# A change to a kernel

A Trainium2 kernel in raw Bass. Each change is traced through the code before it is run; then its result is given, and at the end why.

## The inputs

From the reference program:

~~~python
D_MODEL = 1024
BATCH = 1
SEQ = 1024
DEPTH = 1
CONV_DIM = D_MODEL
CONV_KERNEL = 31
POOL_DIM = D_MODEL
POOL_WINDOWS = (2, 4, 8, 16)
N_POOL_GROUPS = len(POOL_WINDOWS)
POOL_GROUP_DIM = POOL_DIM // N_POOL_GROUPS
POOL_OUT_GROUP_DIM = D_MODEL // N_POOL_GROUPS
D_FF = 2816
FFN_KERNEL = 3
IN_COLS = 2 * CONV_DIM + POOL_DIM + 2 * D_MODEL
EPS = 1e-6
kernel_name = "hybrid_gated_conformer_pool_block"
_drawn_inputs = setup_inputs
def setup_inputs(seed: int = 0) -> dict:
    key = jax.random.key(seed)
    ks = jax.random.split(key, 20)
    f32 = jnp.float32
    nrm = lambda k, shape: jax.random.normal(k, shape, f32)
    L, D = DEPTH, D_MODEL
    return {
        "x": nrm(ks[0], (BATCH, SEQ, D)),
        "w_in": nrm(ks[1], (L, D, IN_COLS)) * D ** -0.5,
        "b_in": nrm(ks[2], (L, IN_COLS)) * 0.02,
        "conv_dw_w": nrm(ks[3], (L, CONV_KERNEL, CONV_DIM)) * CONV_KERNEL ** -0.5,
        "conv_dw_b": nrm(ks[4], (L, CONV_DIM)) * 0.02,
        "conv_ln_g": 1.0 + 0.05 * nrm(ks[5], (L, CONV_DIM)),
        "conv_ln_b": 0.02 * nrm(ks[6], (L, CONV_DIM)),
        "conv_w_out": nrm(ks[7], (L, CONV_DIM, D)) * CONV_DIM ** -0.5,
        "pool_w": nrm(ks[8], (L, N_POOL_GROUPS, POOL_GROUP_DIM, POOL_OUT_GROUP_DIM)) * POOL_GROUP_DIM ** -0.5,
        "pool_scale": 1.0 + 0.05 * nrm(ks[9], (L, D)),
        "mix_w_out": nrm(ks[10], (L, D, D)) * D ** -0.5,
        "norm_mix": 1.0 + 0.05 * nrm(ks[11], (L, D)),
        "ffn_w_up": nrm(ks[12], (L, D, 2 * D_FF)) * D ** -0.5,
        "ffn_dw_w": nrm(ks[13], (L, FFN_KERNEL, 2 * D_FF)) * FFN_KERNEL ** -0.5,
        "ffn_dw_b": nrm(ks[14], (L, 2 * D_FF)) * 0.02,
        "ffn_w_down": nrm(ks[15], (L, D_FF, D)) * D_FF ** -0.5,
        "norm_ffn": 1.0 + 0.05 * nrm(ks[16], (L, D)),
        "norm_final": 1.0 + 0.05 * nrm(ks[17], (D,)),
    }
def setup_inputs(seed=0):
    import zlib
    import numpy as np
    out = dict(_drawn_inputs(seed))
    spreads = {}
    factors = {'b_in': 6.445,
     'conv_dw_b': 4.413,
     'conv_ln_g': 2.858,
     'conv_ln_b': 8.0,
     'ffn_dw_b': 4.066,
     'pool_scale': 3.492,
     'norm_ffn': 2.711}
    for name, (base, spread) in spreads.items():
        noise = np.random.default_rng([zlib.crc32(name.encode()), seed]).standard_normal(out[name].shape)
        drawn = base * np.exp(spread * noise) if base else spread * noise
        out[name] = __import__('jax').numpy.asarray(drawn.astype(out[name].dtype))
    for name, factor in factors.items():
        out[name] = (out[name] * factor).astype(out[name].dtype)
    return out
~~~

## The kernel

This version passes the check below. Parts that the changes do not touch are left out, as marked.

~~~python
EPS = 1e-6
P = 128
SEQ = 1024
HALF = SEQ // 2
PARTS = 4
PART = SEQ // PARTS
DM = 1024
KT = DM // P
TAPS = 31
PAD = TAPS - 1
WINDOWS = (2, 4, 8, 16)
NG = len(WINDOWS)
WPAD = max(WINDOWS)
D_FF = 2816
FT = D_FF // P
CH = 8 * P
CHUNK_PAIRS = 2
STEPS = FT // CHUNK_PAIRS
_cols = {}
_n = 0
for _name, _w in (("norm_mix", KT), ("b_in", 5 * KT), ("conv_w", KT * TAPS), ("conv_b", KT), ("ln_g", KT),
                  ("ln_b", KT), ("scale", KT), ("norm_ffn", KT), ("norm_final", KT),
# ... lines 23 to 25 left out
NPAR = _n
START = tuple((x[0], int(x[1])) for x in (
# ... lines 28 to 30 left out
def in_order():
    return list(START) + [(k, c) for c in range(PAIR0, KT) for k in "ab"]
CHUNK, TURN = {}, {}
# ... lines 34 to 38 left out
N_PAIRS, T_PAIRS = CHUNK["a", PAIR0] - 2 * PAIR0, TURN["a", PAIR0] - 2 * PAIR0
N_OUT = 5 * KT
N_MIX = N_OUT + KT
N_FFN = N_MIX + KT
UPC = 2 * CHUNK_PAIRS
DNC = 2
NCHUNKS = N_FFN + STEPS * (UPC + DNC)
BESIDE = {2: ["glu0"], 4: ["w0", "w1"], 5: ["glu1"], 8: ["lo0", "cs0"], 9: ["glu2"], 12: ["lo1", "cs1", "w2"],
# ... lines 47 to 50 left out
def build(nc, xT, wstream, pool_w, params, outT):
# ... lines 52 to 55 left out
    ACT = mybir.ActivationFunctionType
    ALU = mybir.AluOpType
    MEAN_AT = 5
    SUMMED1 = 4
    FINAL = ((0, HALF), (HALF, HALF + PART), (HALF + PART, SEQ))
    LAST_SQUARES = 2
    STATS_AT = {1: 4, 2: 4}
    BY_POOL = 2
    ctx = ExitStack()
    with ctx:
        def sb(name, cols, dt=f32):
            return ctx.enter_context(nc.sbuf_tensor(name, [P, cols], dt))
        def two_views(name_f32, name_f32r, cols):
            with nc.sbuf_tensor(name_f32, [P, cols], f32) as plain:
                pass
            return plain, sb(name_f32r, cols, f32r)
        def sem(name):
            return ctx.enter_context(nc.semaphore(name))
        def sems(*names):
            return [sem(n) for n in names]
        TS = KT * SEQ
        h_hi, h_lo = sb("h_hi", TS, f32r), sb("h_lo", TS, f32r)
        res = sb("res", TS)
        cv, cv_r = two_views("cv", "cv_r", TS)
        ga, ga_r = two_views("ga", "ga_r", TS)
        raw = sb("raw", 2 * CH)
        w_hi, w_lo = sb("w_hi", 2 * CH, f32r), sb("w_lo", 2 * CH, f32r)
        GLW = PAD + SEQ + 2
        tmp = sb("tmp", 2 * GLW + 2 * SEQ + WPAD)
        par = sb("par", NPAR)
        ones, ident = sb("ones", P), sb("ident", P)
        eps = sb("eps", 1)
        small = sb("small", 64)
        mean_w = sb("mean_w", P)
        ps = ctx.enter_context(nc.psum_tensor("ps", [P, 4 * SEQ], f32))
        def slot(n, a=0, b=SEQ):
            return ps[:, n * SEQ + a:n * SEQ + b]
        def bank(n, a=0, b=HALF):
            return ps[:, n * HALF + a:n * HALF + b]
        def tile(t, i, a=0, b=SEQ):
            return t[:, bass.ds(i * SEQ + a, b - a)]
        def span(h):
            return h * HALF, (h + 1) * HALF
        def part(p):
            return p * PART, (p + 1) * PART
        def par1(name, i):
            return par[:, bass.ds(i + _cols[name], 1)]
        csum = tmp[:, 2 * GLW:2 * GLW + SEQ]
        sgb = tmp[:, 2 * GLW + SEQ:2 * GLW + 2 * SEQ]
        def glu(c, a, n=SEQ):
            return tmp[:, bass.ds((c % 2) * GLW + a, n)]
        sq = [tmp[:, i * GLW:i * GLW + SEQ] for i in range(2)]
        acc_a = [tmp[:, i * SEQ:(i + 1) * SEQ] for i in range(2)]
        acc_b = [tmp[:, (2 + i) * SEQ:(3 + i) * SEQ] for i in range(2)]
        diag = tmp[:, 0:SEQ]
        nt = [tmp[:, 2 * GLW + i * HALF:2 * GLW + (i + 1) * HALF] for i in range(4)]
        n1_sq = [[t[:, i * PART:(i + 1) * PART] for i in range(KT)] for t in (tmp, cv)]
        n1_nt = [[cv[:, i * PART:(i + 1) * PART] for i in range(n, n + 4)] for n in (8, 12)]
        n1_diag = [cv[:, i * PART:(i + 1) * PART] for i in range(16, 16 + PARTS)]
        nf_sq = [tmp[:, i * HALF:(i + 1) * HALF] for i in range(3)]
        nf_sum = [tmp[:, (3 + i) * HALF:(4 + i) * HALF] for i in range(2)]
        nf_diag = [tmp[:, a + 5 * HALF:b + 5 * HALF] for a, b in FINAL]
        nf_scale = tmp[:, 7 * HALF:7 * HALF + PART]
        def nf_square(f, m):
            return nf_sq[(f * KT + m) % 3][:, 0:FINAL[f][1] - FINAL[f][0]]
        XW = WPAD + SEQ
        px = [cv[:, 6 * SEQ:6 * SEQ + XW], ga[:, 6 * SEQ:6 * SEQ + XW]]
        pst = [tmp[:, 2 * GLW + SEQ:2 * GLW + SEQ + XW], res[:, 6 * SEQ:6 * SEQ + XW]]
        pw_raw = res[:, 4 * SEQ:6 * SEQ]
        pp_hi = [ga_r[:, i * SEQ:(i + 1) * SEQ] for i in range(2)]
        pp_lo = [ga_r[:, (2 + i) * SEQ:(3 + i) * SEQ] for i in range(2)]
        GW = 4 * P
        pw_hi = [ga_r[:, (4 + i) * SEQ:(4 + i) * SEQ + GW] for i in range(2)]
        pw_lo = [ga_r[:, (4 + i) * SEQ + GW:(4 + i) * SEQ + 2 * GW] for i in range(2)]
        gain_loaded, par_loaded, pw_loaded, out_stored = sems("gain_loaded", "par_loaded", "pw_loaded", "out_stored")
        xre_loaded = sem("xre_loaded")
        x_loaded = [[sem(f"x_loaded{p}{q}") for q in range(2 if p == 0 else 1)] for p in range(PARTS)]
        raw_loaded = [sem(f"raw_loaded{s}") for s in range(2)]
        split_go, w_hi_done, w_split, w_used = sems("split_go", "w_hi_done", "w_split", "w_used")
        consts, act_go, root_ready = sems("consts", "act_go", "root_ready")
        inverted = sem("inverted")
        s1_half, s1_out, pool_mm = sems("s1_half", "s1_out", "pool_mm")
        n1 = [{n: sem(f"n1_{p}_{n}") for n in ("sq_a", "var", "std", "diag", "bc", "val", "hi", "lo_v") + extra}
              for p, extra in enumerate((("sum", "sq_v"), ("sum",)) + (PARTS - 2) * (("sum", "lo_p"),))]
        pads, sums, pw_hi_done, pw_lo_done, p_mean, p_hi, p_lo = sems(
            "pads", "sums", "pw_hi_done", "pw_lo_done", "p_mean", "p_hi", "p_lo")
        val_out, glu_done, conv_tap, conv_last, cv_done, cs_done, gb_done = sems(
            "val_out", "glu_done", "conv_tap", "conv_last", "cv_done", "cs_done", "gb_done")
        ln = {n: sem("ln_" + n) for n in ("mean", "d", "sq", "sum", "var", "std", "diag", "bc", "n", "z")}
        z_hi, z_lo = sems("z_hi", "z_lo")
        co_a, co_m, co_hi, co_lo = sems("co_a", "co_m", "co_hi", "co_lo")
        x1_done, mix_half = sems("x1_done", "mix_half")
        n2_sq, n2_sum = sems("n2_sq", "n2_sum")
        n2 = [{n: sem(f"n2_{h}_{n}") for n in ("var", "std", "diag", "bc", "val", "hi", "lo_v", "lo_p")} for h in range(2)]
        f_acca, f_accb, f_ca1, f_ca, f_cb1, f_cb, f_gelu, f_g, f_hi, f_lo, dn_mm, dn_ev = sems(
            "f_acca", "f_accb", "f_ca1", "f_ca", "f_cb1", "f_cb", "f_gelu", "f_g", "f_hi", "f_lo", "dn_mm", "dn_ev")
        x2_mm, x2_done, last_gain, last_scale, last_out = sems("x2_mm", "x2_done", "last_gain", "last_scale", "last_out")
        nf = [{n: sem(f"nf_{h}_{n}") for n in ("sq", "sum", "var", "std", "diag", "bc", "out")} for h in range(len(FINAL))]
        block = ctx.enter_context(nc.Block())
        def wait(eng, s, v):
            if not (isinstance(v, int) and v <= 0):
                eng.wait_ge(s, v)
        def out_of(turn):
            return 2 * turn + 2
# ... lines 160 to 162 left out
            def load_x(p):
                n, (a, b) = len(x_loaded[p]), part(p)
                for q in range(n):
                    k = slice(KT // n * q, KT // n * (q + 1))
                    sp.dma_start(x_s[:, k, a:b], x_d[:, k, a:b]).then_inc(x_loaded[p][q], 16)
            def load_weights(s):
                sp.dma_start(raw[:, s * CH:(s + 1) * CH], wstream[s * P:(s + 1) * P, :]).then_inc(raw_loaded[s], 16)
# ... lines 170 to 183 left out
            def store(f, k0, k1, done, n):
                a, b = FINAL[f]
                sp.wait_ge(done, n)
                sp.dma_start(o_d[:, k0:k1, a:b], x_s[:, k0:k1, a:b]).then_inc(out_stored, 16)
# ... lines 188 to 195 left out
        def _(pool):
# ... lines 197 to 203 left out
            def split(n, s, i):
                pool.wait_ge(raw_loaded[s], 16 * (i + 1))
                wait(pool, w_used, n - 1)
                pool.sem_inc(split_go, 1)
                r, hi, lo = (t[:, s * CH:(s + 1) * CH] for t in (raw, w_hi, w_lo))
                pool.tensor_scalar(hi, r, 1.0, 0.0, ALU.mult, ALU.add).then_inc(w_hi_done, 1)
                pool.wait_ge(w_hi_done, n + 1)
                pool.tensor_tensor(lo, r, hi.bitcast(f32), ALU.subtract).then_inc(w_split, 1)
            def beside(what, i):
# ... lines 213 to 218 left out
                if what == "cs":
                    pool.wait_ge(cv_done, i + 1)
                    wait(pool, cs_done, i)
                    pool.tensor_tensor(csum, csum, tile(cv, i), ALU.add).then_inc(cs_done, 1)
                if what == "gb":
                    pool.wait_ge(s1_out, out_of(TURN["b", i]))
# ... lines 225 to 237 left out
            LOOSE = max(BESIDE) // 2 + 1
            for n in range(2):
                split(n, n, 0)
            def low_halves(z, a, b, bufs):
                for k in range(1, KT, 2):
                    pool.wait_ge(z["hi"], k + 1)
                    pool.tensor_tensor(tile(h_lo, k, a, b), bufs[k % 4], tile(h_hi, k, a, b).bitcast(f32),
                                       ALU.subtract).then_inc(z["lo_p"], 1)
# ... lines 246 to 257 left out
            def splits(i0, i1):
                with pool.Fori(i0, i1) as i:
                    for s in range(2):
                        split(2 * i + s, s, i)
            splits(LOOSE, N_FFN // 2 + 1)
            for h in range(2):
                low_halves(n2[h], *span(h), nt)
            splits(N_FFN // 2 + 1, NCHUNKS // 2)
            for f in range(len(FINAL)):
                n = FINAL[f][1] - FINAL[f][0]
                total = nf_sum[f % 2][:, 0:n]
                for m in range(1, KT - (LAST_SQUARES if f == 2 else 0)):
# ... lines 270 to 272 left out
                    elif f == 2:
                        pool.wait_ge(nf[0]["var"], 1)
                    pool.tensor_tensor(total, nf_square(f, 0) if m == 1 else total, nf_square(f, m), ALU.add).then_inc(nf[f]["sum"], 1)
            for f in (1, 2):
                pool.wait_ge(nf[f]["sq"], KT)
                last = [tile(res, k, *FINAL[f]) for k in range(KT - BY_POOL, KT)]
                for j in range(BY_POOL):
                    pool.tensor_scalar(last[j], last[j], par1("norm_final", KT - BY_POOL + j), None, ALU.mult).then_inc(last_gain, 1)
                pool.wait_ge(last_scale, f)
                for j in range(BY_POOL):
# ... lines 283 to 285 left out
        def _(act):
            def deviation(z, std, var, n=HALF // P):
                act.wait_ge(z["var"], 1)
                act.activation(small[:, std:std + n], var[:, 0:n], ACT.Sqrt, bias=eps[:, :]).then_inc(z["std"], 1)
            def root_table():
                act.activation(small[:, 63:64], eps[:, :], ACT.Sqrt).then_inc(root_ready, 1)
            def square1(p, k):
                act.wait_ge(x_loaded[p][k * len(x_loaded[p]) // KT], 16)
                act.activation(n1_sq[p % 2][k], tile(res, k, *part(p)), ACT.Square).then_inc(n1[p]["sq_a"], 1)
# ... lines 295 to 312 left out
            def hold(i):
                if not isinstance(i, int):
                    act.sem_inc(act_go, 1)
# ... lines 316 to 319 left out
            def read_out(turn, second, second_val, out_ap, func, **kw):
                for h in range(2):
                    act.wait_ge(*((s1_half, turn + 1) if h == 0 else (second, second_val)))
                    hold(turn)
                    act.activation(out_ap[:, h * HALF:(h + 1) * HALF], slot(1, *span(h)), func, **kw).then_inc(s1_out, 1)
            def value(c, n):
                act.wait_ge(w_used, n + 1)
                if c == 0:
                    act.wait_ge(pads, 3)
                wait(act, cv_done, c - 1)
                act.activation(glu(c, PAD), slot(0), ACT.Identity, bias=par1("b_in", c)).then_inc(val_out, 1)
            def gate(c, turn, n):
                if c == 6:
                    act.wait_ge(p_lo, 2 * NG)
                read_out(turn, w_used, n + 1, tile(cv, c), ACT.Sigmoid, bias=par1("b_in", KT + c))
            def gate_a(c, turn, n):
                read_out(turn, w_used, n + 1, tile(ga, c), ACT.Sigmoid, bias=par1("b_in", 3 * KT + c))
            def gate_b(c, turn, n):
                wait(act, gb_done, c)
                if isinstance(c, int) and c == 0:
                    act.wait_ge(p_mean, 2 * NG)
                read_out(turn, w_used, n + 1, sgb, ACT.Sigmoid, bias=par1("b_in", 4 * KT + c))
            def pool_in(t, turn, n):
                wait(act, p_lo, 2 * (t // 2))
                read_out(turn, w_used, n + 1, px[t % 2][:, WPAD:], ACT.Identity, bias=par1("b_in", 2 * KT + t))
            def pool_hi(g):
                for j in range(2):
                    act.wait_ge(p_mean, 2 * g + j + 1)
                    wait(act, pool_mm, 2 * g)
                    act.activation(pp_hi[j], px[j][:, WPAD:], ACT.Copy).then_inc(p_hi, 1)
            def pool_out(g, turn):
                for m in range(2):
                    read_out(turn + m, pool_mm, 2 * g + m + 1, tile(res, 2 * g + m), ACT.Copy, scale=par1("scale", 2 * g + m))
# ... lines 353 to 363 left out
            def gate_pair(c):
                gate_a(c, 2 * c + T_PAIRS, 2 * c + N_PAIRS)
                gate_b(c, 2 * c + T_PAIRS + 1, 2 * c + N_PAIRS + 1)
            with act.Fori(PAIR0, MEAN_AT) as c:
                gate_pair(c)
            def ln_squares(c0, c1):
                for c in range(c0, c1):
                    act.wait_ge(ln["d"], c + 1)
                    wait(act, ln["sum"], c - 1)
                    act.activation(sq[c % 2], tile(cv, c), ACT.Square).then_inc(ln["sq"], 1)
# ... lines 374 to 378 left out
            def ln_silu(c0, c1):
                for c in range(c0, c1):
                    act.wait_ge(ln["n"], c + 1)
                    act.activation(tile(cv, c), tile(cv, c), ACT.Silu, bias=par1("ln_b", c), scale=par1("ln_g", c)).then_inc(ln["z"], 1)
# ... lines 383 to 390 left out
            for h in range(2):
                act.wait_ge(*((s1_half, turn + 1) if h == 0 else (w_used, N_OUT)))
                act.activation(sgb[:, h * HALF:(h + 1) * HALF], slot(1, *span(h)), ACT.Sigmoid,
                               bias=par1("b_in", 5 * KT - 1)).then_inc(s1_out, 1)
                for c in range(KT):
                    if h == 0:
                        act.wait_ge(ln["z"], c + 1)
                    act.activation(tile(h_hi, c, *span(h)), tile(cv, c, *span(h)), ACT.Copy).then_inc(z_hi, 1)
            act.wait_ge(z_lo, 2 * KT)
            xr = xT.rearrange("(k p) n -> p k n", p=P)
# ... lines 401 to 409 left out
            for k in range(KT - 1):
                act.wait_ge(x1_done, k + 1)
                wait(act, n2_sum, k - 1)
                act.activation(sq[k % 2], tile(res, k), ACT.Square).then_inc(n2_sq, 1)
            act.wait_ge(n2_sum, KT - 2)
            for h in range(2):
                act.wait_ge(x1_done, KT + h)
                act.activation(sq[(KT - 1) % 2][:, h * HALF:(h + 1) * HALF], tile(res, KT - 1, *span(h)),
                               ACT.Square).then_inc(n2_sq, 1)
            for h in range(2):
                deviation(n2[h], 32 + 8 * h, slot(3, *span(h)))
            for h in range(2):
                for k in range(KT):
                    act.wait_ge(n2[h]["val"], k + 1)
                    act.activation(tile(h_hi, k, *span(h)), nt[k % 4], ACT.Copy).then_inc(n2[h]["hi"], 1)
            def up(p, s, gs, n, dn_need):
                act.wait_ge(w_used, n + 1)
                wait(act, f_g, p - 1)
                act.activation(acc_a[s], slot(2 * s), ACT.Identity, bias=par1("ffn_b", p), scale=par1("ffn_w", p * 3 + 2)).then_inc(f_acca, 1)
                act.wait_ge(f_ca, p + 1)
                act.activation(acc_a[s], acc_a[s], ACT.Gelu_apprx_tanh).then_inc(f_gelu, 1)
                act.wait_ge(w_used, n + 2)
                wait(act, f_lo, p - 1)
                act.activation(acc_b[s], slot(2 * s + 1), ACT.Identity, bias=par1("ffn_b", p + FT), scale=par1("ffn_w", (p + FT) * 3 + 2)).then_inc(f_accb, 1)
                act.wait_ge(f_g, p + 1)
                if dn_need is not None:
                    act.wait_ge(w_used, dn_need)
                act.activation(tile(cv_r, gs), acc_b[s], ACT.Copy).then_inc(f_hi, 1)
            act.wait_ge(n2[1]["lo_v"], KT // 2)
            act.wait_ge(n2[1]["lo_p"], KT // 2)
            up(0, 0, 0, N_FFN, None)
            up(1, 1, 1, N_FFN + 2, None)
            def ffn(i):
                n = N_FFN + UPC + 12 * i
                for s in range(2):
                    up(4 * i + 2 + s, s, 2 + s, n + 2 * s, None if isinstance(i, int) else n)
                for s in range(2):
                    up(4 * i + 4 + s, s, s, n + 6 + 2 * s, n + 6)
# ... lines 448 to 468 left out
        def _(dve):
            n_inverted = [0]
            def invert(z, std, dst, n=HALF // P):
                dve.wait_ge(z["std"], 1)
                dve.reciprocal(small[:, std + n:std + 2 * n], small[:, std:std + n]).then_inc(inverted, 1)
                n_inverted[0] += 1
                dve.wait_ge(inverted, n_inverted[0])
                for j in range(n):
                    dve.tensor_scalar(dst[:, j * P:(j + 1) * P], ident[:, :], small[:, std + n + j:std + n + j + 1], None,
                                      ALU.mult).then_inc(z["diag"], 1)
            def normed(z, a, b, gain, scales, bufs, shared, at=None, between=None):
                dve.wait_ge(z["bc"], 1)
                def low(k):
                    if shared and k % 2:
                        return
                    dve.wait_ge(z["hi"], k + 1)
                    dve.tensor_tensor(tile(h_lo, k, a, b), bufs[k % 4], tile(h_hi, k, a, b).bitcast(f32),
                                      ALU.subtract).then_inc(z["lo_v"], 1)
                for k in range(KT):
                    if k >= 4:
                        if shared and k % 2:
                            dve.wait_ge(z["lo_p"], k // 2 - 1)
                        else:
                            dve.wait_ge(z["lo_v"], k // 2 - 1 if shared else k - 3)
                    dve.scalar_tensor_tensor(out=bufs[k % 4], in0=tile(res, k, a, b), scalar=par1(gain, k),
                                             in1=scales, op0=ALU.mult, op1=ALU.mult).then_inc(z["val"], 1)
                    if k:
                        low(k - 1)
                    if k == at:
                        between()
                low(KT - 1)
            def settled(z, shared):
                dve.wait_ge(z["lo_v"], KT // 2 if shared else KT)
                if shared:
                    dve.wait_ge(z["lo_p"], KT // 2)
            dve.wait_ge(consts, 5)
            for q in range(2):
# ... lines 506 to 509 left out
                for n in (2, 1):
# ... lines 511 to 513 left out
                    else:
                        dve.wait_ge(n1[0]["sum"], 2 * q + 1)
                    dve.tensor_tensor(tmp[:, a:a + n * PART], tmp[:, a:a + n * PART], tmp[:, a + n * PART:a + 2 * n * PART],
                                      ALU.add).then_inc(n1[0]["sum"], 1)
            dve.wait_ge(n1[0]["sum"], 4)
            dve.tensor_tensor(n1_sq[0][0], n1_sq[0][0], n1_sq[0][4], ALU.add).then_inc(n1[0]["sum"], 1)
            dve.wait_ge(gain_loaded, 16)
            def invert1(p):
                invert(n1[p], 4 * p, n1_diag[p], PART // P)
            invert1(0)
            for k in range(1, SUMMED1):
# ... lines 525 to 527 left out
            for p in range(PARTS):
                if p >= 2:
                    settled(n1[p - 2], False)
                normed(n1[p], *part(p), "norm_mix", bank(4 + p % 2, 0, PART), n1_nt[p % 2], p >= 2,
                       None if p + 1 == PARTS else 7 if p == 0 else 4, lambda: invert1(p + 1))
            for z in n1[2:]:
                settled(z, True)
            dve.wait_ge(par_loaded, 16)
            for c in range(2):
                dve.memset(glu(c, 0, PAD), 0.0).then_inc(pads, 1)
            dve.memset(csum, 0.0).then_inc(pads, 1)
            for t in px + pst:
                dve.memset(t[:, 0:WPAD], 0.0).then_inc(pads, 1)
            dve.wait_ge(pads, 7)
            def conv(c, between=(), at=None):
                base = c * (TAPS - 1)
                dve.wait_ge(glu_done, c + 1)
                order = [PAD, PAD - 1] + list(range(PAD - 1))
                for n, t in enumerate(order):
                    if n == at:
                        between()
                    acc, w = slot(2 + n % 2), par1("conv_w", c * TAPS + t)
                    if n == 0:
                        wait(dve, cv_done, c)
                        dve.tensor_scalar(acc, glu(c, t), w, par1("conv_b", c), ALU.mult, ALU.add).then_inc(conv_tap, 1)
                    elif n == 1:
                        dve.tensor_scalar(acc, glu(c, t), w, None, ALU.mult).then_inc(conv_tap, 1)
                    else:
                        dve.wait_ge(conv_tap, base + n - 1)
# ... lines 557 to 559 left out
                dve.wait_ge(conv_last, c + 1)
                dve.tensor_tensor(tile(cv, c), slot(3), tile(cv, c), ALU.add).then_inc(cv_done, 1)
            n_sums = [0]
            def added(ins):
                n_sums[0] += 1
                ins.then_inc(sums, 1)
                dve.wait_ge(sums, n_sums[0])
# ... lines 567 to 579 left out
            conv(0)
            conv(1, lambda: pool_mean(0), 4)
            for c in range(2, 5):
                pool_mean(c - 1)
# ... lines 584 to 587 left out
            dve.wait_ge(cv_done, KT)
            dve.tensor_tensor(csum, csum, tile(cv, KT - 1), ALU.add).then_inc(cs_done, 1)
            dve.wait_ge(ln["mean"], 2)
            def centre(c):
                dve.tensor_tensor(tile(cv, c), tile(cv, c), slot(2), ALU.subtract).then_inc(ln["d"], 1)
            def add_square(squared, summed, k):
                dve.wait_ge(squared, k + 1)
                wait(dve, summed, k)
                if k == 0:
                    dve.tensor_copy(csum, sq[0]).then_inc(summed, 1)
                else:
                    dve.tensor_tensor(csum, csum, sq[k % 2], ALU.add).then_inc(summed, 1)
            for c in range(KT):
                centre(c)
                if c:
                    add_square(ln["sq"], ln["sum"], c - 1)
            add_square(ln["sq"], ln["sum"], KT - 1)
            invert(ln, 16, diag, KT)
            dve.wait_ge(ln["bc"], 1)
            for c in range(KT):
                dve.tensor_tensor(tile(cv, c), tile(cv, c), slot(2), ALU.mult).then_inc(ln["n"], 1)
            for h in range(2):
                for c in range(KT):
                    dve.wait_ge(z_hi, h * KT + c + 1)
                    dve.tensor_tensor(tile(h_lo, c, *span(h)), tile(cv, c, *span(h)), tile(h_hi, c, *span(h)).bitcast(f32),
                                      ALU.subtract).then_inc(z_lo, 1)
            dve.wait_ge(s1_out, out_of(TURN["a", KT - 1]))
            dve.wait_ge(gb_done, KT)
            with dve.Fori(0, KT // 2) as i:
                for j in range(2):
                    m = 2 * i + j
                    dve.wait_ge(w_used, N_OUT + m + 1)
                    dve.tensor_tensor(tile(ga, m), slot(j), tile(ga, m), ALU.mult).then_inc(co_a, 1)
                    dve.wait_ge(co_a, m + 1)
                    dve.tensor_tensor(tile(res, m), tile(ga, m), tile(res, m), ALU.add).then_inc(co_m, 1)
                    dve.wait_ge(co_hi, m + 1)
                    dve.tensor_tensor(tile(ga_r, m), tile(res, m), tile(cv_r, m).bitcast(f32), ALU.subtract).then_inc(co_lo, 1)
            dve.wait_ge(xre_loaded, 16 * (KT // 2))
            for m in range(KT - 1):
                dve.wait_ge(w_used, N_MIX + m + 1)
                dve.tensor_tensor(tile(res, m), slot(m % 2), tile(res, m), ALU.add).then_inc(x1_done, 1)
                if m:
                    add_square(n2_sq, n2_sum, m - 1)
            for h in range(2):
                dve.wait_ge(*((mix_half, 1) if h == 0 else (w_used, N_FFN)))
                dve.tensor_tensor(tile(res, KT - 1, *span(h)), slot((KT - 1) % 2, *span(h)), tile(res, KT - 1, *span(h)),
                                  ALU.add).then_inc(x1_done, 1)
                if h == 0:
                    add_square(n2_sq, n2_sum, KT - 2)
                dve.wait_ge(n2_sq, KT + h)
                dve.wait_ge(n2_sum, KT - 1)
                a, b = span(h)
                dve.tensor_tensor(csum[:, a:b], csum[:, a:b], sq[(KT - 1) % 2][:, a:b], ALU.add).then_inc(n2_sum, 1)
            for h in range(2):
                invert(n2[h], 32 + 8 * h, diag[:, h * HALF:(h + 1) * HALF])
            for h in range(2):
                normed(n2[h], *span(h), "norm_ffn", slot(2, *span(h)), nt, True)
                settled(n2[h], True)
            def up(p, s, gs):
                for f, acc, started, first_tap, done, n in ((p, acc_a[s], f_acca, f_ca1, f_ca, 2 * s),
                                                            (p + FT, acc_b[s], f_accb, f_cb1, f_cb, 2 * s + 1)):
                    dve.wait_ge(started, p + 1)
                    for d, s_done in ((1, first_tap), (2, done)):
                        dve.scalar_tensor_tensor(out=acc[:, d:], in0=slot(n, 0, SEQ - d), scalar=par1("ffn_w", f * 3 + 2 - d),
                                                 in1=acc[:, d:], op0=ALU.mult, op1=ALU.add).then_inc(s_done, 1)
                        if d == 1:
                            dve.wait_ge(s_done, p + 1)
                dve.wait_ge(f_gelu, p + 1)
                dve.wait_ge(f_cb, p + 1)
                dve.tensor_tensor(acc_b[s], acc_a[s], acc_b[s], ALU.mult).then_inc(f_g, 1)
                dve.wait_ge(f_hi, p + 1)
                dve.tensor_tensor(tile(ga_r, gs), acc_b[s], tile(cv_r, gs).bitcast(f32), ALU.subtract).then_inc(f_lo, 1)
            def down(q, n):
                for m in range(KT):
                    if m % 4 == 3:
                        dve.wait_ge(w_used, n + m // 4 + 1)
                    else:
                        dve.wait_ge(dn_mm, 6 * q + m - m // 4 + 1)
                    wait(dve, dn_ev, 8 * q + m)
                    dve.tensor_tensor(tile(res, m), slot(m % 4), tile(res, m), ALU.add).then_inc(dn_ev, 1)
            for s in range(2):
                up(s, s, s)
            def ffn(i):
                n = N_FFN + UPC + 12 * i
                for s in range(2):
                    up(4 * i + 2 + s, s, 2 + s)
                down(2 * i, n + 4)
                for s in range(2):
                    up(4 * i + 4 + s, s, s)
                down(2 * i + 1, n + 10)
            ffn(0)
            with dve.Fori(1, STEPS // 2) as i:
                ffn(i)
            dve.wait_ge(dn_ev, 8 * (STEPS - 1))
            def last_add(f, m):
                dve.wait_ge(x2_mm, f * KT + m + 1)
                t = tile(res, m, *FINAL[f])
                dve.tensor_tensor(t, bank((f * KT + m) % 6, 0, FINAL[f][1] - FINAL[f][0]), t, ALU.add).then_inc(x2_done, 1)
            def final(f, k):
                if k == 0:
                    dve.wait_ge(nf[f]["bc"], 1)
                t = tile(res, k, *FINAL[f])
                dve.scalar_tensor_tensor(out=t, in0=t, scalar=par1("norm_final", k),
                                         in1=bank((7, 0, 2)[f], 0, FINAL[f][1] - FINAL[f][0]),
                                         op0=ALU.mult, op1=ALU.mult).then_inc(nf[f]["out"], 1)
            for m in range(KT):
                last_add(0, m)
            for m in range(KT):
                last_add(1, m)
                if m == STATS_AT[1] + 1:
                    invert(nf[0], 0, nf_diag[0], 4)
            for m in range(KT):
                last_add(2, m)
                if m < 5:
                    final(0, m)
                if m == STATS_AT[2] + 1:
                    invert(nf[1], 8, nf_diag[1], 2)
            for m in range(KT - LAST_SQUARES, KT):
                dve.wait_ge(nf[2]["sq"], m + 1)
# ... lines 707 to 709 left out
            final(0, 5)
            invert(nf[2], 16, nf_diag[2], 2)
            for k in (6, 7):
                final(0, k)
# ... lines 714 to 717 left out
        def _(pe):
            def three(out, a_hi, a_lo, b_hi, b_lo, start, stop):
                nc.tensor.matmul(out, a_hi, b_lo, start=start, stop=False)
                nc.tensor.matmul(out, a_lo, b_hi, start=False, stop=False)
                return nc.tensor.matmul(out, a_hi, b_hi, start=False, stop=stop)
            def half_tile(s, out, h, mov_hi, mov_lo, ready=None):
                for k in range(KT):
                    if ready:
                        pe.wait_ge(*ready(h, k))
                    c = s * CH + k * P
                    last = three(out, w_hi[:, c:c + P], w_lo[:, c:c + P],
                                 tile(mov_hi, k, *span(h)), tile(mov_lo, k, *span(h)), k == 0, k == KT - 1)
                return last
            def project(n, s, dst, mov_hi, mov_lo, ready=None, half_sem=None):
                pe.wait_ge(w_split, n + 1)
                for h in range(2):
                    last = half_tile(s, slot(dst, *span(h)), h, mov_hi, mov_lo, ready)
                    if h or half_sem:
                        last.then_inc(w_used if h else half_sem, 1)
            def pair_part(n, dst, a, b, ready, used=None, half_sem=None, between={}):
                blocks = [(k, j) for k in range(KT) for j in range(2)]
                if used:
                    blocks.sort(key=lambda kj: kj[1])
                for k, j in blocks:
                    if j == 0:
                        if k in between:
                            between[k]()
                        pe.wait_ge(*ready(k))
                    if a == 0 and k == 0:
                        pe.wait_ge(w_split, n + j + 1)
                    c = ((n + j) % 2) * CH + k * P
                    last = three(slot(dst + j, a, b), w_hi[:, c:c + P], w_lo[:, c:c + P],
                                 tile(h_hi, k, a, b), tile(h_lo, k, a, b), k == 0, k == KT - 1)
                    if k == KT - 1 and used:
                        last.then_inc(used, 1)
                    elif k == KT - 1 and j and half_sem:
                        last.then_inc(half_sem, 1)
            def mean_of(dst, src, wait_for, done):
                pe.wait_ge(*wait_for)
                nc.tensor.matmul(dst, mean_w[:, :], src, start=True, stop=True).then_inc(done, 1)
            def variance(dst, srcs, done, n=HALF // P):
                for wait_for, _ in srcs:
                    pe.wait_ge(*wait_for)
                for j in range(n):
                    for i, (_, src) in enumerate(srcs):
                        last = nc.tensor.matmul(dst[:, j:j + 1], src[:, j * P:(j + 1) * P], mean_w[:, 0:1],
                                                start=i == 0, stop=i == len(srcs) - 1)
                last.then_inc(done, 1)
            def broadcast(z, dst, src):
                n = src.shape[-1]
                pe.wait_ge(z["diag"], n // P)
                for a in range(0, n, HALF):
                    b = min(a + HALF, n)
                    last = nc.tensor.matmul(dst[:, a:b], ones[:, :], src[:, a:b], start=True, stop=True)
                last.then_inc(z["bc"], 1)
            def low_of(z, shared):
                if not shared:
                    return lambda k: (z["lo_v"], k + 1)
                return lambda k: (z["lo_p"] if k % 2 else z["lo_v"], k // 2 + 1)
            pe.wait_ge(consts, 5)
            def variance1(p):
                squares = n1_sq[p % 2]
                variance(bank(6 + p % 2), [((n1[p]["sum"], 5 if p == 0 else KT - 1), squares[0])], n1[p]["var"], PART // P)
            def broadcast1(p):
                if p >= 2:
                    pe.wait_ge(n1[p - 2]["val"], KT)
                broadcast(n1[p], bank(4 + p % 2, 0, PART), n1_diag[p])
            def keep_busy(n):
                for _ in range(n):
                    nc.tensor.matmul(bank(7, 0, P), ones[:, :], ident[:, :], start=True, stop=True)
            keep_busy(19)
            variance1(0)
            keep_busy(3)
            broadcast1(0)
            keep_busy(3)
            for p in range(PARTS):
                between = {}
                if p + 1 < PARTS:
                    between[6 if p == 0 else 1] = lambda: variance1(p + 1)
                    if p:
                        between[4] = lambda: broadcast1(p + 1)
                pair_part(0, 0, *part(p), low_of(n1[p], p >= 2), w_used if p + 1 == PARTS else None,
                          s1_half if p == 1 else None, between)
                if p == 0:
                    broadcast1(1)
            def through_slot1(kind_n, s, turn):
                pe.wait_ge(w_split, kind_n + 1)
                for h in range(2):
                    wait(pe, s1_out, 2 * turn + h - 1)
                    last = half_tile(s, slot(1, *span(h)), h, h_hi, h_lo)
                    last.then_inc(w_used if h else s1_half, 1)
            def value(c, n, s):
                wait(pe, val_out, c)
                project(n, s, 0, h_hi, h_lo)
            def pool_map(g, turn):
                pe.wait_ge(pw_lo_done, g + 1)
                pe.wait_ge(p_lo, 2 * (g + 1))
                for m in range(2):
                    for h in range(2):
                        pe.wait_ge(s1_out, 2 * (turn + m) + h - 1)
                        for k in range(2):
                            c = (2 * k + m) * P
                            last = three(slot(1, *span(h)), pw_hi[g % 2][:, c:c + P], pw_lo[g % 2][:, c:c + P],
                                         pp_hi[k][:, h * HALF:(h + 1) * HALF], pp_lo[k][:, h * HALF:(h + 1) * HALF],
                                         k == 0, k == 1)
                        last.then_inc(pool_mm if h else s1_half, 1)
            for kind, i in START[2:]:
                if kind == "m":
                    pool_map(i, TURN[kind, i])
                elif kind == "v":
                    value(i, CHUNK[kind, i], CHUNK[kind, i] % 2)
                else:
                    through_slot1(CHUNK[kind, i], CHUNK[kind, i] % 2, TURN[kind, i])
            def gate_pairs(c0, c1):
                with pe.Fori(c0, c1) as c:
                    for j in range(2):
                        through_slot1(2 * c + N_PAIRS + j, j, 2 * c + T_PAIRS + j)
            gate_pairs(PAIR0, MEAN_AT)
            for h in range(2):
                mean_of(slot(2, *span(h)), csum[:, h * HALF:(h + 1) * HALF], (cs_done, KT), ln["mean"])
            gate_pairs(MEAN_AT, MEAN_AT + 1)
            variance(slot(3), [((ln["sum"], KT), csum)], ln["var"], KT)
            through_slot1(2 * (MEAN_AT + 1) + N_PAIRS, 0, 2 * (MEAN_AT + 1) + T_PAIRS)
            broadcast(ln, slot(2), diag)
            through_slot1(2 * (MEAN_AT + 1) + N_PAIRS + 1, 1, 2 * (MEAN_AT + 1) + T_PAIRS + 1)
            gate_pairs(MEAN_AT + 2, KT)
            def pairs(first_n, free, read_out, mov_hi, mov_lo, ready, last_half=None):
                def two(i):
                    for j in range(2):
                        if isinstance(i, int) and i == 0:
                            pe.wait_ge(*free[j])
                        else:
                            pe.wait_ge(read_out, 2 * i + j - 1)
                        project(first_n + 2 * i + j, j, j, mov_hi, mov_lo,
                                ready if isinstance(i, int) and i == 0 and j == 0 else None,
                                last_half if isinstance(i, int) and i and j else None)
                two(0)
                n = KT // 2 - (last_half is not None)
                with pe.Fori(1, n) as i:
                    two(i)
                if last_half is not None:
                    two(KT // 2 - 1)
            pairs(N_OUT, ((val_out, KT), (s1_out, out_of(TURN["b", KT - 1]))), co_a, h_hi, h_lo, lambda h, k: (z_lo, h * KT + k + 1))
            pairs(N_MIX, ((co_a, KT - 1), (co_a, KT)), x1_done, cv_r, ga_r, lambda h, k: (co_lo, k + 1), mix_half)
            for h in range(2):
                a, b = span(h)
                variance(slot(3, a, b), [((n2_sum, KT + h), csum[:, a:b])], n2[h]["var"])
            for h in range(2):
                broadcast(n2[h], slot(2, *span(h)), diag[:, h * HALF:(h + 1) * HALF])
            def up(p, s, n, dn):
                wait(pe, f_cb, p - 1)
                for j in range(2):
                    if dn is not None:
                        pe.wait_ge(dn_ev, dn + 2 * s + j)
                    project(n + j, j, 2 * s + j, h_hi, h_lo)
            def down(q, n, gs):
                pe.wait_ge(f_lo, 2 * q + 2)
                for m in range(KT):
                    if m % 4 == 0:
                        pe.wait_ge(w_split, n + m // 4 + 1)
                    if m < 4:
                        pe.wait_ge(f_cb, 2 * q + 3 + m // 2)
                    else:
                        pe.wait_ge(dn_ev, 8 * q + m - 3)
                    for h in range(2):
                        last = down_part(slot(m % 4, *span(h)), m, *span(h), gs)
                    last.then_inc(w_used if m % 4 == 3 else dn_mm, 1)
            def down_part(out, m, a, b, gs):
                for k in range(2):
                    c = (m // 4) * CH + ((m % 4) * 2 + k) * P
                    last = three(out, w_hi[:, c:c + P], w_lo[:, c:c + P],
                                 tile(cv_r, gs + k, a, b), tile(ga_r, gs + k, a, b), k == 0, k == 1)
                return last
            for h in range(2):
                pair_part(N_FFN, 0, *span(h), low_of(n2[h], True), w_used if h else None)
            up(1, 1, N_FFN + 2, None)
            def ffn(i):
                n = N_FFN + UPC + 12 * i
                for s in range(2):
                    up(4 * i + 2 + s, s, n + 2 * s, None if isinstance(i, int) else 16 * i - 3)
                down(2 * i, n + 4, 0)
                for s in range(2):
                    up(4 * i + 4 + s, s, n + 6 + 2 * s, 16 * i + 5)
                down(2 * i + 1, n + 10, 2)
            ffn(0)
            with pe.Fori(1, STEPS // 2) as i:
                ffn(i)
            q, n = STEPS - 1, NCHUNKS - 2
            pe.wait_ge(f_lo, 2 * q + 2)
            pe.wait_ge(dn_ev, 8 * q)
            def final_variance(f):
                n = FINAL[f][1] - FINAL[f][0]
                variance(bank(6, 4 * f, 4 * f + 4), [((nf[f]["sum"], KT - 1), nf_sum[f % 2])], nf[f]["var"], n // P)
            def final_broadcast(f, dst):
                broadcast(nf[f], bank(dst, 0, FINAL[f][1] - FINAL[f][0]), nf_diag[f])
            for f, (a, b) in enumerate(FINAL):
                for m in range(KT):
                    t = f * KT + m
                    if m % 4 == 0:
                        pe.wait_ge(w_split, n + m // 4 + 1)
                    wait(pe, x2_done, t - 5)
                    down_part(bank(t % 6, 0, b - a), m, a, b, 0).then_inc(x2_mm, 1)
                    if f and m == STATS_AT[f]:
                        final_variance(f - 1)
                    if f == 2 and m == 0:
                        final_broadcast(0, 7)
            pe.wait_ge(x2_done, 2 * KT + 6)
            for f, dst in ((1, 0), (1, 1)):
                final_broadcast(f, dst)
            final_variance(2)
            for f, dst in ((2, 2), (2, 3)):
                final_broadcast(f, dst)
def lay_out(np, x, w_in, b_in, conv_dw_w, conv_dw_b, conv_ln_g, conv_ln_b, conv_w_out, pool_w, pool_scale,
            mix_w_out, norm_mix, ffn_w_up, ffn_dw_w, ffn_dw_b, ffn_w_down, norm_ffn, norm_final):
    def block_tiles(w):
        k, n = w.shape
        return w.reshape(k // P, P, n // P, P).transpose(2, 1, 0, 3).reshape(n // P, P, k)
    parts = {kind: block_tiles(w_in[0][:, i * DM:(i + 1) * DM]) for kind, i in _part.items()}
    chunks = [parts[kind][i] for kind, i in in_order() if kind != "m"]
    chunks += list(block_tiles(conv_w_out[0])) + list(block_tiles(mix_w_out[0]))
    up = block_tiles(ffn_w_up[0])
    dn = ffn_w_down[0].reshape(STEPS, CHUNK_PAIRS, P, 2, 4, P).transpose(0, 3, 2, 4, 1, 5).reshape(STEPS, 2, P, CH)
    def ups(q):
        return [t for p in range(CHUNK_PAIRS * q, CHUNK_PAIRS * (q + 1)) for t in (up[p], up[p + FT])]
# ... lines 942 to 946 left out
    def per_channel(v):
        return v.reshape(-1, P).T
# ... lines 949 to 951 left out
    params = np.ascontiguousarray(np.concatenate([
        per_channel(norm_mix[0]), per_channel(b_in[0]),
        conv_dw_w[0].reshape(TAPS, KT, P).transpose(2, 1, 0).reshape(P, KT * TAPS),
        per_channel(conv_dw_b[0]), per_channel(conv_ln_g[0]), per_channel(conv_ln_b[0]), per_channel(pool_scale[0]),
        per_channel(norm_ffn[0]), per_channel(norm_final),
        ffn_dw_w[0].reshape(3, 2 * FT, P).transpose(2, 1, 0).reshape(P, 2 * FT * 3),
        per_channel(ffn_dw_b[0]), np.broadcast_to(edge.reshape(1, -1), (P, NG * WPAD)),
# ... lines 959 to 961 left out
def kernel(**inputs):
# ... lines 963 to 968 left out
    args = [nc.dram_tensor(f"in_{n}", arrays[n].shape, mybir.dt.float32, kind="ExternalInput").ap()
            for n in ("xT", "wstream", "pool_w", "params")]
    out = nc.dram_tensor("outT", (DM, SEQ), mybir.dt.float32, kind="ExternalOutput").ap()
    build(nc, *args, out)
    r = run_bass_kernel_spmd(nc, [{f"in_{n}": a for n, a in arrays.items()}], core_ids=[0])
    return np.ascontiguousarray(r.results[0]["outT"].T)[None]
~~~

## The check

Each version is built for the chip and then run in the instruction-level simulator with its race detector on. The run must end, and the outputs must be finite and agree with the reference within bounds. A version can fail by a data race, a semaphore race, a deadlock, NaN or inf, wrong values, a read of memory that it has not written, or a refusal by the build. The simulator fills memory that was never written with NaN and refuses most reads of bytes that still belong to an earlier tile.

## Change 1, to the kernel above

~~~diff
--- before.py
+++ after.py
@@ -634,14 +634,15 @@
                                   ALU.add).then_inc(x1_done, 1)
                 if h == 0:
                     add_square(n2_sq, n2_sum, KT - 2)
+                else:
+                    invert(n2[0], 32, diag[:, 0:HALF])
                 dve.wait_ge(n2_sq, KT + h)
                 dve.wait_ge(n2_sum, KT - 1)
                 a, b = span(h)
                 dve.tensor_tensor(csum[:, a:b], csum[:, a:b], sq[(KT - 1) % 2][:, a:b], ALU.add).then_inc(n2_sum, 1)
             for h in range(2):
-                invert(n2[h], 32 + 8 * h, diag[:, h * HALF:(h + 1) * HALF])
-            for h in range(2):
-                normed(n2[h], *span(h), "norm_ffn", slot(2, *span(h)), nt, True)
+                normed(n2[h], *span(h), "norm_ffn", slot(2, *span(h)), nt, True, None if h else 1,
+                       lambda: invert(n2[1], 40, diag[:, HALF:SEQ]))
                 settled(n2[h], True)
             def up(p, s, gs):
                 for f, acc, started, first_tap, done, n in ((p, acc_a[s], f_acca, f_ca1, f_ca, 2 * s),
@@ -859,11 +860,14 @@
                     two(KT // 2 - 1)
             pairs(N_OUT, ((val_out, KT), (s1_out, out_of(TURN["b", KT - 1]))), co_a, h_hi, h_lo, lambda h, k: (z_lo, h * KT + k + 1))
             pairs(N_MIX, ((co_a, KT - 1), (co_a, KT)), x1_done, cv_r, ga_r, lambda h, k: (co_lo, k + 1), mix_half)
-            for h in range(2):
-                a, b = span(h)
-                variance(slot(3, a, b), [((n2_sum, KT + h), csum[:, a:b])], n2[h]["var"])
-            for h in range(2):
+            def variance2(h):
+                variance(slot(3, *span(h)), [((n2_sum, KT + h), csum[:, h * HALF:(h + 1) * HALF])], n2[h]["var"])
+            def broadcast2(h):
                 broadcast(n2[h], slot(2, *span(h)), diag[:, h * HALF:(h + 1) * HALF])
+            variance2(0)
+            keep_busy(6)
+            broadcast2(0)
+            variance2(1)
             def up(p, s, n, dn):
                 wait(pe, f_cb, p - 1)
                 for j in range(2):
@@ -889,7 +893,8 @@
                                  tile(cv_r, gs + k, a, b), tile(ga_r, gs + k, a, b), k == 0, k == 1)
                 return last
             for h in range(2):
-                pair_part(N_FFN, 0, *span(h), low_of(n2[h], True), w_used if h else None)
+                pair_part(N_FFN, 0, *span(h), low_of(n2[h], True), w_used if h else None,
+                          between={} if h else {2: lambda: broadcast2(1)})
             up(1, 1, N_FFN + 2, None)
             def ffn(i):
                 n = N_FFN + UPC + 12 * i
~~~

### Trace

1. The hunks, in the diff's order.
 - DVE, mix tail: in the `h == 1` trip `invert(n2[0], 32, diag[:, 0:HALF])` is added before the last csum add. It touches `small` 32..39, `diag` 0..511, and semaphores `inverted` and `n2[0]["diag"]`.
 - DVE, norm: the loop of two inverts is removed. `normed(n2[0], ...)` gets `at=1` and a `between` that runs `invert(n2[1], 40, diag[:, HALF:SEQ])`.
 - PE: the order becomes `variance2(0)`, `keep_busy(6)`, `broadcast2(0)`, `variance2(1)`. These touch banks 6, 7, 4 and 7, with `csum` and `diag` as sources.
 - PE, first FFN pair: `between={2: lambda: broadcast2(1)}` in the `h == 0` trip, writing bank 5.

2. Addresses in `tmp`, with GLW = 30 + 1024 + 2 = 1056. `diag` is 0..1023. `sq[0]` is 0..1023 and `sq[1]` is 1056..2079. `csum` is 2112..3135. `nt[i]` begins at 2112 + 512i, so `nt[0]` is 2112..2623, `nt[1]` is 2624..3135, `nt[2]` is 3136..3647 and `nt[3]` is 3648..4159. Hence `nt[0]` is the first half of `csum`, and `nt[1]` is the second half.

3. First hunk: may `diag[:, 0:HALF]` be written while `sq[0]` is live? The last square (k = 7) uses `sq[1]`. `sq[0]` last holds k = 6, which `add_square(n2_sq, n2_sum, KT - 2)` reads in the `h == 0` trip after `n2_sq` reaches 7. That add raises `n2_sum` to 7, and `dve.wait_ge(n2_sum, KT - 1)` in the same trip waits for it. The overlay is safe.

4. Can the early invert hang? It waits for `n2[0]["std"]`. ACT issues both half squares first, and the second waits `x1_done` >= 9, which the DVE add just before the invert raises. ACT then waits `n2[0]["var"]`. PE raises that after `n2_sum` >= 8: seven from k = 0..6 and one from the `h == 0` trip. All precede the invert, so it proceeds. Afterwards DVE waits `n2_sq` >= 9, already on its way, and its add makes `n2_sum` 9. No cycle appears.

5. The `inverted` counter: `n_inverted[0]` counts in the order in which the code is emitted, and the closure is called inside `normed` in that same order. The results occupy `small` 36..39 and 44..47, separate from the std columns 32..35 and 40..43. These counts agree.

6. `keep_busy(6)` writes bank 7, columns 0..127. `variance2(0)` writes bank 6, columns 0..3, which ACT reads in `deviation`. These are different banks, so the collision rule of the Trainium skill's PSUM page is not met. `variance2(1)` then writes bank 7, columns 0..3, with `start` true, overwriting the filler on the same engine; that page states that PE writes land in issue order. Earlier DVE conv use of slot 3 ended before the `cs_done` wait. `ones` and `ident` are covered by the `consts` wait. The filler is clean.

7. Does the PE order hang? `broadcast2(0)` waits `n2[0]["diag"]` >= 4, supplied in step 4. `variance2(1)` waits `n2_sum` >= 9, which DVE raises without needing the broadcast. Then ACT's `deviation(n2[1], ...)` runs, before its `hi` copies. DVE's `low(0)` at k = 1 waits `hi` >= 1, so it gets past only after `deviation` 1 has been issued. The `between` invert then finds its std. In PE's `pair_part`, k = 0 needs `lo_v` 1 and k = 1 needs `lo_p` 1 from the Pool engine, and `broadcast2(1)` at k = 2 needs the four diag increments that DVE makes at k = 1. No loop of waits.

8. Banks in the last hunk: `pair_part` with `h == 0` writes banks 0 and 2, `broadcast2(1)` writes bank 5, and DVE reads bank 4 as the scale. They are disjoint. `normed(n2[1])` waits for its own `bc`.

9. The removed loop carried waits: both inverts waited for `std` of both halves before any `normed`. Each std follows its `var`, so both reads of `csum` by PE had finished before `nt` was written. Does anything in the new code still give that order? DVE after the csum add:
 - `dve.wait_ge(z["bc"], 1)`, with z = n2[0];
 - k = 0: `scalar_tensor_tensor(out=bufs[0], ...)` writes 2112..2623; `if k` is false, and `at` is 1, so nothing else runs;
 - k = 1: `scalar_tensor_tensor(out=bufs[1], ...)` writes 2624..3135, and only after it come `low(0)` and `between()`.
 The `lo_p`/`lo_v` waits begin at k = 4.

10. The other side: `variance2(1)` reads `csum[:, 512:1024]`, which is 2624..3135, as the stationary operand of four matmuls. It is issued after `broadcast2(0)`, whose last matmul raises `bc`. So `bc` >= 1 says nothing about `variance2(1)`. Its completion is announced by `n2[1]["var"]`, which only ACT waits on; the result reaches DVE through `hi` in `low(0)` or `std` in the `between` invert. Both lie behind the k = 1 write.

11. The k = 0 write of `nt[0]` is safe: `variance2(0)` completed through `var`, `std`, the invert, `diag` and `bc`. For k = 1 the chain is absent: after `n2_sum` = 9 and `bc` = 1, PE reading 2624..3135 and DVE overwriting it are concurrent. DVE normally spends one 512-column instruction at k = 0 first, so the values may survive by timing, but nothing orders the accesses. The Trainium skill's overview page says that engines run in parallel and synchronize only through semaphores, and that unsynchronized access to the same memory is a real hazard.

12. Remaining places: in later trips, `nt[1]` at k = 5 follows `lo_p` and `hi`, well after `std` 1. The `h == 1` trip of `normed` follows `settled`. Neither adds a fault.

13. Weighing: no deadlock, bank clash or count error was found. The unordered pair in steps 9 to 11 is present on every schedule as a missing edge, and the race detector is on. The forecast is a data race on `tmp` columns 2624..3135, between the `variance2(1)` matmul reads and the DVE write of `nt[1]`. Wrong values are possible only if DVE wins that race, and rank below it.

Verdict before the run: it fails with a data race (chance of passing: 4 in 100).

### Result

The version failed with a data race.

~~~text
RaceCondition: Single-core race (core 0)
WRITE(tmp) without proper synchronization with prior op READ(tmp) which is PE instruction #2941, but this WRITE is only synchronized with PE instructions through #2940.
Prior Instruction I-6195 :  PE Matmult wait:S[n2_sum]>=9 out=[dt.float32@ps_set+3584:[[4096, 128], [1, 1]]] in=[dt.float32@mean_w_set:[[128, 128], [1, 1]], dt.float32@tmp_set+2624:[[4176, 128], [1, 128]]] start_tensor_calc=True stop_tensor_calc=True tile_size=(128, 128) tile_position=(0, 0) 
Current Instruction I-2859 : DVE TensorScalarPtr out=[dt.float32@tmp_set+2624:[[4176, 128], [1, 512]]] in=[dt.float32@res_set+1024:[[8192, 128], [1, 512]], dt.float32@par_set+329:[[584, 128], [1, 1]], dt.float32@ps_set+2048:[[4096, 128], [1, 512]]] op0=AluOpType.mult reverse0=False op1=AluOpType.mult reverse1=False apply_transpose=False is_tensor_scalar_addr=False is_scalar_tensor_tensor=True is_tensor_tensor_scan=False negate_second_output=False  update:S[n2_0_val]++1
~~~

## Trying a fix

Steps 9 to 11 found it: PE's `n2_sum` >= 9 matmul reads `tmp` from 2624, and DVE's k = 1 write of `nt[1]`, updating `n2_0_val`, lacks an edge behind it. Calling `between` at k = 0 puts its `std` wait, which follows `n2[1]["var"]`, before that write.

~~~diff
--- before.py
+++ after.py
@@ -642,5 +642,5 @@
                 dve.tensor_tensor(csum[:, a:b], csum[:, a:b], sq[(KT - 1) % 2][:, a:b], ALU.add).then_inc(n2_sum, 1)
             for h in range(2):
-                normed(n2[h], *span(h), "norm_ffn", slot(2, *span(h)), nt, True, None if h else 1,
+                normed(n2[h], *span(h), "norm_ffn", slot(2, *span(h)), nt, True, None if h else 0,
                        lambda: invert(n2[1], 40, diag[:, HALF:SEQ]))
                 settled(n2[h], True)
~~~

The variance semaphore rises on the last of the four matmuls, ACT waits for it before `std`, and DVE then waits for `std` before writing `nt[1]`. The new risk is a deadlock at k = 0, but PE needs only `n2_sum` 9 and `bc` does not depend on `normed`; ACT issues `deviation` before its `hi` copies. `inverted` still counts in emission order, and `diag` 512..1023 is free. A second hidden fault is the smaller remaining risk. Chance of passing: 93 in 100.

The patched version passed the check.

The run confirms that the message's race is gone and that no deadlock or second fault showed; the patched version was not run on a chip. The patch cures the fault. It gives up the overlap of `normed(n2[0])`'s k = 1 product with `variance2(1)`, which the shared columns rule out, and that product now also waits for the second invert. The other hunks stay; none was tested alone.

## Why change 1 failed

The deciding rule is that of the Trainium skill's overview page: engines run in parallel and are ordered only through semaphores, so unsynced access to the same memory is a hazard. Before the change, both inverts stood ahead of `normed`, and each waited for a `std` that follows its `var`, which kept the overlaid `csum` intact until PE had read it. A chip could compute the second half's variance from overwritten `csum`; that outcome was not run.

The trace in hindsight. The forecast was right, and by the real cause. Steps 9 to 11 decided it and hold: the removed inverts had carried the wait for both `std`, and `bc` covers PE only as far as `broadcast2(0)`. The patched version passed with the early invert, `keep_busy(6)` and the new PE order kept, which bears out steps 3 to 8 as far as the check goes, with the second invert now at k = 0 and not at the k = 1 of step 7: no deadlock, no race and right values. The bank claims of steps 6 and 8 were traced in the code. One remark of step 6 rested on left-out lines: those that fill `ones` and `ident` and raise `consts` are not printed.

To carry over. When a wait is moved, or a group of waits is split, list the reads that the waits had covered in their old place, and check each buffer overlaid on those bytes at its first write; a semaphore raised by an earlier PE instruction says nothing about a later one.
